# A change to a kernel

A Trainium2 kernel in Tile for eight cores. Each change is traced through the code before it is run; then its result is given, and at the end why.

## The reference

~~~python
import jax, jax.numpy as jnp
from jax import lax
import numpy as np
D_MODEL = 1024
BATCH = 1
SEQ = 2048
DEPTH = 1
HEAD_DIM = 64
ATTN_WIDTH = 3 * D_MODEL // 4
N_ATTN_HEADS = ATTN_WIDTH // HEAD_DIM
CONV_WIDTH = D_MODEL - ATTN_WIDTH
MIX_WIDTH = ATTN_WIDTH + CONV_WIDTH
IN_WIDTH = 4 * ATTN_WIDTH + 4 * CONV_WIDTH
CONV_K = 3
DILATED_PATTERNS = ((128, 1), (512, 4), (2048, 16))
BLOCK = 128
ROPE_THETA = 10000.0
NORM_EPS = 1e-6
kernel_name = "hybrid_dilated_attn_shortconv_layer"
def rmsnorm(x, g):
    xf = x.astype(jnp.float32)
    y = xf * lax.rsqrt(jnp.mean(xf * xf, axis=-1, keepdims=True) + NORM_EPS)
    return (y * g.astype(jnp.float32)).astype(x.dtype)
def rope(t, pos):
    half = t.shape[-1] // 2
    inv_freq = ROPE_THETA ** (-jnp.arange(half, dtype=jnp.float32) * 2.0 / t.shape[-1])
    ang = pos.astype(jnp.float32)[:, None] * inv_freq[None, :]
    cos = jnp.cos(ang)[None, :, None, :]
    sin = jnp.sin(ang)[None, :, None, :]
    tf = t.astype(jnp.float32)
    t1, t2 = tf[..., :half], tf[..., half:]
    out = jnp.concatenate([t1 * cos - t2 * sin, t2 * cos + t1 * sin], axis=-1)
    return out.astype(t.dtype)
def banded_window_attn(q, k, v, window_keys):
    N, L, H, hd = q.shape
    Lp = -(-L // BLOCK) * BLOCK
    padw = ((0, 0), (0, Lp - L), (0, 0), (0, 0))
    q, k, v = jnp.pad(q, padw), jnp.pad(k, padw), jnp.pad(v, padw)
    nb = Lp // BLOCK
    qb = q.reshape(N, nb, BLOCK, H, hd)
    kb = k.reshape(N, nb, BLOCK, H, hd)
    vb = v.reshape(N, nb, BLOCK, H, hd)
    shift = ((0, 0), (1, 0), (0, 0), (0, 0), (0, 0))
    kk = jnp.concatenate([jnp.pad(kb, shift)[:, :-1], kb], axis=2)
    vv = jnp.concatenate([jnp.pad(vb, shift)[:, :-1], vb], axis=2)
    s = jnp.einsum('nbqhd,nbkhd->nbhqk', qb, kk).astype(jnp.float32) * (hd ** -0.5)
    qi = jnp.arange(BLOCK)[:, None]
    kj = jnp.arange(2 * BLOCK)[None, :]
    dist = qi + BLOCK - kj
    key_abs = jnp.arange(nb)[:, None, None] * BLOCK + kj[None] - BLOCK
    valid = (dist >= 0)[None] & (dist <= window_keys)[None] & (key_abs >= 0)
    s = jnp.where(valid[None, :, None], s, -jnp.inf)
    m = jnp.max(s, axis=-1, keepdims=True)
    p = jnp.exp(s - m)
    den = jnp.sum(p, axis=-1, keepdims=True)
    lse = (m + jnp.log(den))[..., 0]
    o = jnp.einsum('nbhqk,nbkhd->nbqhd', (p / den).astype(v.dtype), vv)
    o = o.reshape(N, Lp, H, hd)[:, :L]
    lse = lse.transpose(0, 1, 3, 2).reshape(N, Lp, H)[:, :L]
    return o, lse
def dilated_window_attn(q, k, v, window, dilation):
    B, S, H, hd = q.shape
    L = S // dilation
    def to_res(t):
        return t.reshape(B, L, dilation, H, hd).transpose(0, 2, 1, 3, 4).reshape(B * dilation, L, H, hd)
    o, lse = banded_window_attn(to_res(q), to_res(k), to_res(v), window // dilation)
    o = o.reshape(B, dilation, L, H, hd).transpose(0, 2, 1, 3, 4).reshape(B, S, H, hd)
    lse = lse.reshape(B, dilation, L, H).transpose(0, 2, 1, 3).reshape(B, S, H)
    return o, lse
def causal_depthwise_conv(u, w):
    S = u.shape[1]
    up = jnp.pad(u, ((0, 0), (CONV_K - 1, 0), (0, 0)))
    y = up[:, 0:S] * w[0]
    for j in range(1, CONV_K):
        y = y + up[:, j:j + S] * w[j]
    return y
def setup_float32(seed: int = 0) -> dict:
    key = jax.random.key(0)
    ks = jax.random.split(key, 6)
    x = jax.random.normal(ks[0], (BATCH, SEQ, D_MODEL), jnp.float32)
    norm_pre_g = 1.0 + 0.01 * jax.random.normal(ks[1], (D_MODEL,), jnp.float32)
    w_in = jax.random.normal(ks[2], (D_MODEL, IN_WIDTH), jnp.float32) * D_MODEL ** -0.5
    conv_w = jax.random.normal(ks[3], (CONV_K, CONV_WIDTH), jnp.float32) * CONV_K ** -0.5
    w_out = jax.random.normal(ks[4], (MIX_WIDTH, D_MODEL), jnp.float32) * MIX_WIDTH ** -0.5
    norm_post_g = 1.0 + 0.01 * jax.random.normal(ks[5], (D_MODEL,), jnp.float32)
    return {"x": x, "norm_pre_g": norm_pre_g, "w_in": w_in, "conv_w": conv_w,
            "w_out": w_out, "norm_post_g": norm_post_g}
def reference_float32(x, norm_pre_g, w_in, conv_w, w_out, norm_post_g):
    B, S, _ = x.shape
    pos = jnp.arange(S)
    for _layer in range(DEPTH):
        h = rmsnorm(x, norm_pre_g)
        z = jnp.einsum('bsd,de->bse', h, w_in)
        A, C = ATTN_WIDTH, CONV_WIDTH
        cuts = np.cumsum([A, A, A, A, C, C, C])
        q, k, v, g_attn, c_h, c_b, c_c, g_conv = jnp.split(z, cuts, axis=-1)
        q = rope(q.reshape(B, S, N_ATTN_HEADS, HEAD_DIM), pos)
        k = rope(k.reshape(B, S, N_ATTN_HEADS, HEAD_DIM), pos)
        v = v.reshape(B, S, N_ATTN_HEADS, HEAD_DIM)
        outs, lses = [], []
        for window, dilation in DILATED_PATTERNS:
            o_i, lse_i = dilated_window_attn(q, k, v, window, dilation)
            outs.append(o_i)
            lses.append(lse_i)
        mix_w = jax.nn.softmax(jnp.stack(lses, axis=0), axis=0)
        o = jnp.sum(mix_w[..., None] * jnp.stack(outs, axis=0).astype(jnp.float32), axis=0)
        attn_out = o.astype(x.dtype).reshape(B, S, ATTN_WIDTH) * jax.nn.silu(g_attn)
        conv_out = c_b * causal_depthwise_conv(c_c * c_h, conv_w.astype(x.dtype))
        conv_out = conv_out * jax.nn.silu(g_conv)
        mixed = jnp.concatenate([attn_out, conv_out], axis=-1)
        y = jnp.einsum('bse,ed->bsd', mixed, w_out)
        x = x + rmsnorm(y, norm_post_g)
    return x
_drawn_inputs = setup_float32
def setup_float32(seed=0):
    import zlib
    import numpy as np
    out = dict(_drawn_inputs(seed))
    spreads = {}
    factors = {'norm_pre_g': 3.561, 'norm_post_g': 7.66}
    for name, (base, spread) in spreads.items():
        noise = np.random.default_rng([zlib.crc32(name.encode()), seed]).standard_normal(out[name].shape)
        drawn = base * np.exp(spread * noise) if base else spread * noise
        out[name] = __import__('jax').numpy.asarray(drawn.astype(out[name].dtype))
    for name, factor in factors.items():
        out[name] = (out[name] * factor).astype(out[name].dtype)
    return out
def setup_inputs():
    return {k: jnp.asarray(v).astype(jnp.bfloat16) for k, v in setup_float32(0).items()}
def reference(**inputs):
    out = reference_float32(**{k: v.astype(jnp.float32) for k, v in inputs.items()})
    return jax.tree.map(lambda v: v.astype(jnp.bfloat16), out)
~~~

## The kernel

This version passes the check below.

~~~python
import numpy as np
import ml_dtypes
from concourse import mybir
import concourse.bass as bass
BF = mybir.dt.bfloat16
F32 = mybir.dt.float32
ACTF = mybir.ActivationFunctionType
ALU = mybir.AluOpType
SHIFT = 24.0
LO, HI = float(np.exp(-70.0)), float(np.exp(70.0))
NPBF = ml_dtypes.bfloat16
def input_shard_spec():
    return {}
def _consts():
    pos = np.arange(2048, dtype=np.float64)
    inv = 10000.0 ** (-np.arange(32, dtype=np.float64) * 2.0 / 64)
    ang = inv[:, None] * pos[None, :]
    cos = np.tile(np.cos(ang), (4, 1))
    s = np.sin(ang)
    sin = np.concatenate([-s, s, -s, s], 0)
    cs = np.stack([cos, sin], 1).astype(NPBF)
    perm = np.zeros((128, 128))
    for p in range(128):
        perm[p ^ 32, p] = 1.0
    ident = np.eye(128)
    sq = np.stack([ident, perm], 1).astype(NPBF)
    k = np.arange(128)[:, None]
    mb = np.zeros((2, 128, 192))
    for par in range(2):
        a, i = np.divmod(np.arange(64), 32)
        q = 64 * a + 32 * par + i
        R, c = np.divmod(np.arange(64), 8)
        j4 = 16 * R + 8 * par + c
        R, c = np.divmod(np.arange(16), 2)
        j16 = 4 * R + 2 * par + c
        mb[par, :, 0:64] = k <= q[None]
        mb[par, :, 64:128] = k <= j4[None]
        for t in range(4):
            mb[par, :, 128 + 16 * t:144 + 16 * t] = k <= 32 * t + j16[None]
    mbp = np.zeros((2, 128, 128))
    for par in range(2):
        a, i = np.divmod(np.arange(64), 32)
        q = 64 * a + 32 * par + i
        R, c = np.divmod(np.arange(64), 8)
        j4 = 16 * R + 8 * par + c
        mbp[par, :, 0:64] = k >= q[None]
        mbp[par, :, 64:128] = k >= j4[None]
    maskb = np.concatenate([mb, mbp], 2).astype(NPBF)
    sel = np.zeros((8, 14, 128))
    for i in range(6):
        sel[i, i, 0:64] = 1
        if i >= 4:
            sel[i + 2, i, 64:128] = 1
    for i in range(4):
        for p in range(2):
            sel[2 * i + p, 6 + 2 * i + p, 64:128] = 1
    pair = (np.arange(128)[:, None] % 64 == np.arange(128)[None] % 64).astype(np.float32)
    hm = np.ones((8, 8), np.float32)
    hm[0, 0:2] = 0.0
    return cs, sq, maskb, sel.astype(NPBF), pair, hm
def _exact_consts():
    ang = np.arange(2048, dtype=np.float64)[:, None] * (10000.0 ** (-np.arange(32, dtype=np.float64) * 2.0 / 64))[None]
    c, s = np.cos(ang), np.sin(ang)
    rp = np.concatenate([c, c, -s, s], 1).astype(np.float32)
    qi = np.arange(128)[:, None]
    kj = np.arange(256)[None]
    ok = (qi + 128 - kj >= 0) & (qi + 128 - kj <= 128)
    mk = np.stack([ok, ok & (kj >= 128)], 0)
    return rp, np.where(mk, 0.0, -1e30).astype(np.float32), np.eye(128).astype(NPBF)
def exact_path(tc, ins, out):
    nc = tc.nc
    x = ins["x"][0]
    rp_d, mk_d, id_d = [nc.inline_tensor(a, name=f"ecst{i}") for i, a in enumerate(_exact_consts())]
    qkv = nc.dram_tensor("e_qkv", [2048, 2304], BF)
    gz = nc.dram_tensor("e_gz", [2048, 1280], F32)
    uz = nc.dram_tensor("e_uz", [2050, 256], F32)
    num = nc.dram_tensor("e_num", [3, 2048, 768], F32)
    md = nc.dram_tensor("e_md", [3, 2048, 24], F32)
    with tc.sbuf_pool(name="ec", bufs=1) as ec:
        idn = ec.tile([128, 128], BF, name="e_idn")
        nc.sync.dma_start(out=idn[:], in_=id_d[:, :])
        g8 = ec.tile([128, 1024], BF, name="e_g")
        nc.sync.dma_start(out=g8[:], in_=ins["norm_pre_g"].rearrange("(o d) -> o d", o=1).broadcast_to([128, 1024]))
        gp = ec.tile([128, 1024], BF, name="e_gp")
        nc.sync.dma_start(out=gp[:], in_=ins["norm_post_g"].rearrange("(o d) -> o d", o=1).broadcast_to([128, 1024]))
        cw = ec.tile([128, 3, 256], BF, name="e_cw")
        for j in range(3):
            nc.sync.dma_start(out=cw[:, j, :], in_=ins["conv_w"][j:j + 1, :].broadcast_to([128, 256]))
        mh = ec.tile([128, 1], F32, name="e_mh")
        nc.vector.memset(mh[:], -0.5)
        zr = ec.tile([2, 256], F32, name="e_zr")
        nc.vector.memset(zr[:], 0.0)
        nc.sync.dma_start(out=uz[0:2, :], in_=zr[:])
        def rms(wkp, xt):
            sq = wkp.tile([128, 1024], F32, name="e_sq")
            ss = wkp.tile([128, 1], F32, name="e_ss")
            nc.scalar.activation(sq[:], xt, ACTF.Square, accum_out=ss[:])
            nc.vector.tensor_scalar(ss[:], ss[:], 1.0 / 1024, 1e-6, op0=ALU.mult, op1=ALU.add)
            nc.gpsimd.tensor_tensor(ss[:], ss[:], mh[:], op=ALU.pow)
            return ss
        def silu(wkp, z, n, name):
            th = wkp.tile([128, n], F32, name=name)
            nc.scalar.activation(th[:], z, ACTF.Tanh, scale=0.5)
            nc.vector.tensor_scalar(th[:], th[:], 0.5, 0.5, op0=ALU.mult, op1=ALU.add)
            nc.vector.tensor_tensor(th[:], th[:], z, op=ALU.mult)
            return th
        with tc.sbuf_pool(name="e1", bufs=1) as e1, tc.psum_pool(name="ep1", bufs=2) as ep:
            wi = e1.tile([128, 8, 4096], BF, name="e_wi")
            nc.sync.dma_start(out=wi[:], in_=ins["w_in"].rearrange("(k p) e -> p k e", p=128))
            with tc.For_i(0, 16, 1) as i:
                r0 = i * 128
                xt = e1.tile([128, 1024], BF, name="e_x")
                nc.sync.dma_start(out=xt[:], in_=x[bass.ds(r0, 128), :])
                rp = e1.tile([128, 4, 32], F32, name="e_rp")
                nc.sync.dma_start(out=rp[:], in_=rp_d[bass.ds(r0, 128), :].rearrange("p (a f) -> p a f", a=4))
                rs = rms(e1, xt[:])
                h = e1.tile([128, 1024], BF, name="e_h")
                nc.vector.scalar_tensor_tensor(h[:], xt[:], rs[:], g8[:], op0=ALU.mult, op1=ALU.mult)
                hT = e1.tile([128, 8, 128], BF, name="e_hT")
                for k in range(8):
                    tp = ep.tile([128, 128], BF, name="e_tp")
                    nc.tensor.transpose(tp[:], h[:, 128 * k:128 * k + 128], idn[:])
                    nc.vector.tensor_copy(hT[:, k, :], tp[:])
                z = e1.tile([128, 4096], F32, name="e_z")
                for e in range(8):
                    ps = ep.tile([128, 512], F32, name="e_ps")
                    for k in range(8):
                        nc.tensor.matmul(ps[:], hT[:, k, :], wi[:, k, 512 * e:512 * e + 512], start=(k == 0), stop=(k == 7))
                    nc.scalar.activation(z[:, 512 * e:512 * e + 512], ps[:], ACTF.Copy)
                ro = e1.tile([128, 2304], BF, name="e_ro")
                zv = z[:, 0:1536].rearrange("p (h a f) -> p h a f", a=2, f=32)
                t1 = e1.tile([128, 24, 2, 32], F32, name="e_t1")
                t2 = e1.tile([128, 24, 2, 32], F32, name="e_t2")
                nc.vector.tensor_tensor(t1[:], zv, rp[:, 0:2, :].unsqueeze(1).to_broadcast([128, 24, 2, 32]), op=ALU.mult)
                for a in range(2):
                    nc.vector.tensor_tensor(t2[:, :, a, :], zv[:, :, 1 - a, :], rp[:, 2 + a, :].unsqueeze(1).to_broadcast([128, 24, 32]), op=ALU.mult)
                nc.vector.tensor_tensor(ro[:, 0:1536], t1[:].rearrange("p h a f -> p (h a f)"), t2[:].rearrange("p h a f -> p (h a f)"), op=ALU.add)
                nc.scalar.activation(ro[:, 1536:2304], z[:, 1536:2304], ACTF.Copy)
                nc.sync.dma_start(out=qkv[bass.ds(r0, 128), :], in_=ro[:])
                go = e1.tile([128, 1280], F32, name="e_go")
                nc.vector.tensor_copy(go[:, 0:768], silu(e1, z[:, 2304:3072], 768, "e_s1")[:])
                nc.vector.tensor_tensor(go[:, 768:1024], silu(e1, z[:, 3840:4096], 256, "e_s2")[:], z[:, 3328:3584], op=ALU.mult)
                nc.vector.memset(go[:, 1024:1280], 0.0)
                nc.sync.dma_start(out=gz[bass.ds(r0, 128), :], in_=go[:])
                u = e1.tile([128, 256], F32, name="e_u")
                nc.vector.tensor_tensor(u[:], z[:, 3072:3328], z[:, 3584:3840], op=ALU.mult)
                nc.sync.dma_start(out=uz[bass.ds(r0 + 2, 128), :], in_=u[:])
        for pi, d in enumerate((1, 4, 16)):
            with tc.sbuf_pool(name=f"e2_{d}", bufs=1) as e2, tc.psum_pool(name=f"ep2_{d}", bufs=2) as ep:
                nb = 16 // d
                with tc.For_i(0, 16, 1) as u:
                    res = u // nb
                    blk = u % nb
                    fst = (nb - blk) // nb
                    def rows(t, s, c0, c1):
                        return t[bass.ds(s, 128, d), c0:c1]
                    mk = e2.tile([128, 256], F32, name="e_mk")
                    nc.sync.dma_start(out=mk[:], in_=mk_d[bass.ds(fst, 1), :, :].rearrange("o p f -> p (o f)"))
                    cur = nc.s_assert_within(blk * (128 * d) + res, 0, 2047 - 127 * d, skip_runtime_bounds_check_because="blk < 16 // d and res < d")
                    prv = nc.s_assert_within((blk - 1 + fst) * (128 * d) + res, 0, 2047 - 127 * d, skip_runtime_bounds_check_because="the first block is its own predecessor")
                    qc = e2.tile([128, 2304], BF, name="e_qc")
                    nc.sync.dma_start(out=qc[:], in_=rows(qkv, cur, 0, 2304))
                    kp = e2.tile([128, 1536], BF, name="e_kp")
                    nc.sync.dma_start(out=kp[:], in_=rows(qkv, prv, 768, 2304))
                    nm = e2.tile([128, 768], F32, name="e_nm")
                    mo = e2.tile([128, 24], F32, name="e_mo")
                    for h2 in range(6):
                        tp = ep.tile([128, 3, 128], BF, name="e_tq")
                        for j, src in enumerate((qc[:, 128 * h2:128 * h2 + 128], kp[:, 128 * h2:128 * h2 + 128], qc[:, 768 + 128 * h2:896 + 128 * h2])):
                            nc.tensor.transpose(tp[:, j, :], src, idn[:])
                        qk = e2.tile([128, 3, 128], BF, name="e_qk")
                        nc.vector.tensor_copy(qk[:], tp[:])
                        for hh in range(2):
                            hd = 2 * h2 + hh
                            pr = slice(64 * hh, 64 * hh + 64)
                            sp_ = ep.tile([128, 256], F32, name="e_sp")
                            nc.tensor.matmul(sp_[:], qk[pr, 0, :], qk[pr, 1:3, :].rearrange("p a k -> p (a k)"), start=True, stop=True)
                            s = e2.tile([128, 256], F32, name="e_s")
                            nc.vector.scalar_tensor_tensor(s[:], sp_[:], 0.125, mk[:], op0=ALU.mult, op1=ALU.add)
                            nc.vector.reduce_max(mo[:, hd:hd + 1], s[:], axis=mybir.AxisListType.X)
                            ng = e2.tile([128, 1], F32, name="e_ng")
                            nc.vector.tensor_scalar(ng[:], mo[:, hd:hd + 1], -1.0, None, op0=ALU.mult)
                            p = e2.tile([128, 256], BF, name="e_p")
                            nc.scalar.activation(p[:], s[:], ACTF.Exp, bias=ng[:], accum_out=mo[:, 12 + hd:13 + hd])
                            pt = ep.tile([128, 2, 128], BF, name="e_pt")
                            for j in range(2):
                                nc.tensor.transpose(pt[:, j, :], p[:, 128 * j:128 * j + 128], idn[:])
                            pT = e2.tile([128, 2, 128], BF, name="e_pT")
                            nc.vector.tensor_copy(pT[:], pt[:])
                            op_ = ep.tile([128, 64], F32, name="e_op")
                            nc.tensor.matmul(op_[:], pT[:, 0, :], kp[:, 768 + 64 * hd:832 + 64 * hd], start=True, stop=False)
                            nc.tensor.matmul(op_[:], pT[:, 1, :], qc[:, 1536 + 64 * hd:1600 + 64 * hd], start=False, stop=True)
                            nc.vector.tensor_copy(nm[:, 64 * hd:64 * hd + 64], op_[:])
                    nc.sync.dma_start(out=rows(num[pi], cur, 0, 768), in_=nm[:])
                    nc.sync.dma_start(out=rows(md[pi], cur, 0, 24), in_=mo[:])
        with tc.sbuf_pool(name="e3", bufs=1) as e3, tc.psum_pool(name="ep3", bufs=2) as ep:
            wo = e3.tile([128, 8, 1024], BF, name="e_wo")
            nc.sync.dma_start(out=wo[:], in_=ins["w_out"].rearrange("(k p) d -> p k d", p=128))
            with tc.For_i(0, 16, 1) as i:
                r0 = i * 128
                nm = e3.tile([128, 3, 768], F32, name="e_nm3")
                mo = e3.tile([128, 3, 24], F32, name="e_mo3")
                for pi in range(3):
                    nc.sync.dma_start(out=nm[:, pi, :], in_=num[pi, bass.ds(r0, 128), :])
                    nc.sync.dma_start(out=mo[:, pi, :], in_=md[pi, bass.ds(r0, 128), :])
                go = e3.tile([128, 1280], F32, name="e_go3")
                nc.sync.dma_start(out=go[:], in_=gz[bass.ds(r0, 128), :])
                us = e3.tile([128, 3, 256], F32, name="e_us")
                for j in range(3):
                    nc.sync.dma_start(out=us[:, j, :], in_=uz[bass.ds(r0 + j, 128), :])
                xt = e3.tile([128, 1024], BF, name="e_x3")
                nc.sync.dma_start(out=xt[:], in_=x[bass.ds(r0, 128), :])
                mx = e3.tile([128, 12], F32, name="e_mx")
                nc.vector.tensor_tensor(mx[:], mo[:, 0, 0:12], mo[:, 1, 0:12], op=ALU.max)
                nc.vector.tensor_tensor(mx[:], mx[:], mo[:, 2, 0:12], op=ALU.max)
                w = e3.tile([128, 3, 12], F32, name="e_w")
                D = e3.tile([128, 12], F32, name="e_D")
                t = e3.tile([128, 12], F32, name="e_t")
                for pi in range(3):
                    nc.vector.tensor_tensor(w[:, pi, :], mo[:, pi, 0:12], mx[:], op=ALU.subtract)
                    nc.scalar.activation(w[:, pi, :], w[:, pi, :], ACTF.Exp)
                    if pi == 0:
                        nc.vector.tensor_tensor(D[:], w[:, 0, :], mo[:, 0, 12:24], op=ALU.mult)
                    else:
                        nc.vector.tensor_tensor(t[:], w[:, pi, :], mo[:, pi, 12:24], op=ALU.mult)
                        nc.vector.tensor_tensor(D[:], D[:], t[:], op=ALU.add)
                nc.vector.reciprocal(D[:], D[:])
                o = e3.tile([128, 12, 64], F32, name="e_o")
                for pi in range(3):
                    nc.vector.tensor_tensor(w[:, pi, :], w[:, pi, :], D[:], op=ALU.mult)
                    nv = nm[:, pi, :].rearrange("p (h e) -> p h e", h=12)
                    nc.vector.tensor_tensor(nv, nv, w[:, pi, :].unsqueeze(2).to_broadcast([128, 12, 64]), op=ALU.mult)
                    if pi == 1:
                        nc.vector.tensor_tensor(o[:], nm[:, 0, :].rearrange("p (h e) -> p h e", h=12), nv, op=ALU.add)
                    if pi == 2:
                        nc.vector.tensor_tensor(o[:], o[:], nv, op=ALU.add)
                mix = e3.tile([128, 1024], BF, name="e_mix")
                nc.vector.tensor_tensor(mix[:, 0:768], o[:].rearrange("p h e -> p (h e)"), go[:, 0:768], op=ALU.mult)
                for j in range(3):
                    nc.vector.tensor_tensor(us[:, j, :], us[:, j, :], cw[:, j, :], op=ALU.mult)
                    if j:
                        nc.vector.tensor_tensor(us[:, 0, :], us[:, 0, :], us[:, j, :], op=ALU.add)
                nc.vector.tensor_tensor(mix[:, 768:1024], us[:, 0, :], go[:, 768:1024], op=ALU.mult)
                mT = e3.tile([128, 8, 128], BF, name="e_mT")
                for k in range(8):
                    tp = ep.tile([128, 128], BF, name="e_tp3")
                    nc.tensor.transpose(tp[:], mix[:, 128 * k:128 * k + 128], idn[:])
                    nc.vector.tensor_copy(mT[:, k, :], tp[:])
                y = e3.tile([128, 1024], F32, name="e_y")
                for hf in range(2):
                    ps = ep.tile([128, 512], F32, name="e_ps3")
                    for k in range(8):
                        nc.tensor.matmul(ps[:], mT[:, k, :], wo[:, k, 512 * hf:512 * hf + 512], start=(k == 0), stop=(k == 7))
                    nc.scalar.activation(y[:, 512 * hf:512 * hf + 512], ps[:], ACTF.Copy)
                rs = rms(e3, y[:])
                nc.vector.scalar_tensor_tensor(y[:], y[:], rs[:], gp[:], op0=ALU.mult, op1=ALU.mult)
                ot = e3.tile([128, 1024], BF, name="e_ot")
                nc.vector.tensor_tensor(ot[:], y[:], xt[:], op=ALU.add)
                nc.sync.dma_start(out=out[bass.ds(r0, 128), :], in_=ot[:])
def kernel(tc, ins, outs):
    nc = tc.nc
    out = outs[0][0]
    with tc.sbuf_pool(name="fl", bufs=1) as fl:
        bsum = fl.tile([1, 1], F32, name="bsum")
        bint = fl.tile([1, 1], mybir.dt.int32, name="bint")
        main_path(tc, ins, out, bsum, bint)
        bad = nc.values_load(bint[:], min_val=0, max_val=1)
        with tc.If(bad != 0):
            exact_path(tc, ins, out)
def main_path(tc, ins, out, bsum, bint):
    nc = tc.nc
    x = ins["x"][0]
    w_in, w_out, conv_w = ins["w_in"], ins["w_out"], ins["conv_w"]
    cs_d, sq_d, mb_d, sel_d, pair_d, hm_d = [
        nc.inline_tensor(a, name=f"cst{i}") for i, a in enumerate(_consts())
    ]
    pid = nc.sync.partition_id()
    pidg = nc.gpsimd.partition_id()
    pidv = nc.vector.partition_id()
    parv = (pidv % 2) * 32
    with (
        tc.sbuf_pool(name="sb", bufs=1) as sb,
        tc.sbuf_pool(name="wk", bufs=2) as wk,
        tc.sbuf_pool(name="pp", bufs=4) as pp,
        tc.sbuf_pool(name="w1", bufs=1) as w1,
        tc.psum_pool(name="pm", bufs=2) as pm,
        tc.psum_pool(name="pst", bufs=4) as pst,
        tc.psum_pool(name="po", bufs=1) as po,
    ):
        xo = sb.tile([128, 2, 1024], BF, name="xo")
        for t in range(4):
            nc.sync.dma_start(
                out=xo[64 * (t % 2):64 * (t % 2) + 64, t // 2, :],
                in_=x[bass.ds(pid * 64 + 512 * t, 64), :])
        sq = sb.tile([128, 2, 128], BF, name="sq")
        nc.scalar.dma_start(out=sq[:], in_=sq_d[:, :, :])
        ident = sq[:, 0, :]
        perm = sq[:, 1, :]
        g8 = sb.tile([14, 128], BF, name="g8")
        nc.scalar.dma_start(out=g8[0:8, :], in_=ins["norm_pre_g"].rearrange("(k p) -> k p", k=8))
        nc.scalar.dma_start(out=g8[8:14, :], in_=conv_w.rearrange("j (a p) -> (j a) p", p=128))
        wgc = sb.tile([128, 8, 1792], BF, name="wgc")
        wgc_src = w_in[:, 2304:4096].rearrange("(k p) e -> p k e", p=128)
        for a, b in ((0, 384), (384, 768)):
            nc.sync.dma_start(out=wgc[:, :, a:b], in_=wgc_src[:, :, a:b])
        wqkv = sb.tile([128, 3, 8, 128], BF, name="wqkv")
        offa = nc.s_assert_within(pid * 128 - ((pid + 2) // 8) * 192, 0, 704, skip_runtime_bounds_check_because="pid is in range(8)")
        offb = (pid // 2) * 128 + 64
        for m in (1, 0, 2):
            nc.sync.dma_start(out=wqkv[:, m, :, 0:64],
                              in_=w_in[:, bass.ds(offa + 768 * m, 64)].rearrange("(k p) e -> p k e", p=128))
            nc.sync.dma_start(out=wqkv[:, m, :, 64:128],
                              in_=w_in[:, bass.ds(offb + 768 * m, 64)].rearrange("(k p) e -> p k e", p=128))
        mh = sb.tile([128, 1], F32, name="mh")
        nc.vector.memset(mh[:], -0.5)
        nsh = sb.tile([128, 1], F32, name="nsh")
        nc.vector.memset(nsh[:], -SHIFT)
        one8 = sb.tile([8, 1], F32, name="one8")
        nc.vector.memset(one8[:], 1.0)
        V1 = sb.tile([128, 16, 192], BF, name="V1")
        V4 = sb.tile([128, 16, 192], BF, name="V4")
        V16 = sb.tile([128, 16, 192], BF, name="V16")
        nc.gpsimd.memset(V1[:, :, 64:128], 1.0)
        ss = sb.tile([128, 2], F32, name="ss")
        ho = sb.tile([128, 2, 1024], BF, name="ho")
        nc.scalar.activation(ho[:, 0, :], xo[:, 0, :], ACTF.Square, accum_out=ss[:, 0:1])
        nc.vector.scalar_tensor_tensor(ho[:, 1, :], xo[:, 1, :], 1.0, xo[:, 1, :], op0=ALU.mult, op1=ALU.mult, accum_out=ss[:, 1:2])
        rr = sb.tile([128, 2], F32, name="rr")
        for a in range(2):
            nc.vector.tensor_scalar(rr[:, a:a + 1], ss[:, a:a + 1], 1.0 / 1024, 1e-6, op0=ALU.mult, op1=ALU.add)
            nc.gpsimd.tensor_tensor(rr[:, a:a + 1], rr[:, a:a + 1], mh[:], op=ALU.pow)
            nc.vector.tensor_scalar(ho[:, a, :], xo[:, a, :], rr[:, a:a + 1], None, op0=ALU.mult)
        gps = pst.tile([128, 14], BF, name="s")
        nc.tensor.transpose(gps[:], g8[:], ident[0:14, 0:14])
        gT = sb.tile([128, 8], F32, name="gT")
        nc.vector.tensor_copy(gT[:], gps[:, 0:8])
        cwT = sb.tile([128, 6], F32, name="cwT")
        nc.vector.tensor_scalar(cwT[:], gps[:, 8:14], 0.5, None, op0=ALU.mult)
        hT = sb.tile([128, 8, 4, 66], BF, name="hT")
        for a in range(2):
            for k4 in range(2):
                tp = pst.tile([128, 4, 128], BF, name="s")
                for kk in range(4):
                    k = 4 * k4 + kk
                    nc.tensor.transpose(tp[:, kk, :], ho[:, a, 128 * k:128 * k + 128], ident)
                for kk in range(4):
                    k = 4 * k4 + kk
                    o_ = hT[:, k, 2 * a:2 * a + 2, 2:66]
                    i_ = tp[:, kk, :].rearrange("p (t i) -> p t i", t=2)
                    if kk % 2 == 0:
                        nc.vector.tensor_scalar(o_, i_, gT[:, k:k + 1], None, op0=ALU.mult)
                    else:
                        nc.scalar.activation(o_, i_, ACTF.Copy, scale=gT[:, k:k + 1])
        ev = [sb.tile([128, 8, 512], BF, name=f"ev{t}") for t in range(4)]
        rc = [sb.tile([128, 8, 64], BF, name=f"rc{t}") for t in range(4)]
        dn = [sb.tile([8, 96], BF, name=f"dn{t}") for t in range(4)]
        bad8 = sb.tile([1, 8, 4], BF, name="bad8")
        badc = sb.tile([8, 4], F32, name="badc")
        gat = [nc.dram_tensor(f"gatd{t}", [128, 8, 512], BF) if t < 2 else sb.tile([128, 8, 512], BF, name=f"gat{t}") for t in range(4)]
        with tc.collective(replica_groups=[list(range(8))],
                           shared_outs=[e[:] for e in ev + rc + dn + gat + [bad8]], sems=13) as cc:
            for t in range(4):
                n = cc.remote_dma_broadcast_einops(ev[t][:], hT[:, :, t, 2:66], remote_sem=cc.sems[t],
                                                   repeat="R p k f -> S p k (R f)")
                cc.wait_inc(cc.sems[t], n, acquire=[ev[t][:]])
            with tc.issue_after(cc.last_trigger.ins):
                xh = sb.tile([8, 1024], BF, name="xh")
                nc.gpsimd.dma_start(out=xh[0:2, :], in_=x[bass.ds((pidg * 64 + 2046) % 2048, 2), :])
                for t in range(1, 4):
                    nc.gpsimd.dma_start(out=xh[2 * t:2 * t + 2, :], in_=x[bass.ds(pidg * 64 + (512 * t - 2), 2), :])
                hm = sb.tile([8, 1], F32, name="hm")
                nc.gpsimd.dma_start(out=hm[:], in_=hm_d[bass.ds(pidg, 1), :].rearrange("o p -> p o"))
                cs = sb.tile([128, 2, 2048], BF, name="cs")
                nc.gpsimd.dma_start(out=cs[:], in_=cs_d[:, :, :])
                mb = sb.tile([128, 320], BF, name="mb")
                nc.gpsimd.dma_start(out=mb[:], in_=mb_d[bass.ds(pidg % 2, 1), :, :].rearrange("o p f -> p (o f)"))
                for a, b in ((768, 1280), (1280, 1792)):
                    nc.gpsimd.dma_start(out=wgc[:, :, a:b], in_=wgc_src[:, :, a:b])
                sel = sb.tile([8, 14, 128], BF, name="sel")
                nc.gpsimd.dma_start(out=sel[:], in_=sel_d[:, :, :])
                pair = sb.tile([128, 128], F32, name="pair")
                nc.gpsimd.dma_start(out=pair[:], in_=pair_d[:, :])
                wo = sb.tile([128, 8, 1024], BF, name="wo")
                nc.gpsimd.dma_start(out=wo[:], in_=w_out.rearrange("(k p) d -> p k d", p=128))
                gp = sb.tile([128, 512], BF, name="gp")
                xr = sb.tile([128, 4, 512], BF, name="xr")
                for h in range(2):
                    nc.gpsimd.dma_start(out=gp[64 * h:64 * h + 64, :],
                                        in_=ins["norm_post_g"][512 * h:512 * h + 512].rearrange("(o d) -> o d", o=1).broadcast_to([64, 512]))
                    nc.gpsimd.dma_start(out=xr[64 * h:64 * h + 64, :, :],
                                        in_=x.rearrange("(t n) d -> n t d", t=4)[bass.ds(pidg * 64, 64), :, 512 * h:512 * h + 512])
            ssh = sb.tile([8, 1], F32, name="ssh")
            hh = sb.tile([8, 1024], BF, name="hh")
            rh = sb.tile([8, 1], F32, name="rh")
            def halo():
                nc.scalar.activation(hh[:], xh[:], ACTF.Square, accum_out=ssh[:])
                nc.vector.tensor_scalar(rh[:], ssh[:], 1.0 / 1024, 1e-6, op0=ALU.mult, op1=ALU.add)
                nc.gpsimd.tensor_tensor(rh[:], rh[:], mh[0:8, :], op=ALU.pow)
                nc.vector.tensor_scalar(hh[:], xh[:], rh[:], hm[:], op0=ALU.mult, op1=ALU.mult)
                tph = pst.tile([128, 8, 8], BF, name="s")
                for k in range(8):
                    nc.tensor.transpose(tph[:, k, :], hh[:, 128 * k:128 * k + 128], ident[0:8, 0:8])
                nc.vector.tensor_tensor(hT[:, :, :, 0:2], tph[:].rearrange("p k (t i) -> p k t i", t=4),
                                        gT[:].unsqueeze(2).unsqueeze(3).to_broadcast([128, 8, 4, 2]), op=ALU.mult)
            sg = sb.tile([128, 6, 256], BF, name="sg")
            hTo = hT[:, :, :, 2:66]
            def silu2(dst, ps):
                th = w1.tile([128, 256], F32, name="th")
                nc.scalar.activation(th[:], ps, ACTF.Tanh, scale=0.5)
                nc.vector.scalar_tensor_tensor(dst, th[:], 1.0, ps, op0=ALU.add, op1=ALU.mult)
            def gate(i):
                ps = pm.tile([128, 512], F32, name="mm")
                for k in range(8):
                    nc.tensor.matmul(ps[:, 0:256], wgc[:, k, 128 * i:128 * i + 128], hTo[:, k], start=(k == 0), stop=(k == 7))
                silu2(sg[:, i, :], ps[:, 0:256])
            cv = sb.tile([128, 2, 256], BF, name="cv")
            def conv(a):
                def proj(c, halo):
                    ps = pm.tile([128, 512], F32, name="mm")
                    n = 264 if halo else 256
                    for k in range(8):
                        nc.tensor.matmul(ps[:, 0:n], wgc[:, k, 768 + 256 * c + 128 * a:768 + 256 * c + 128 * a + 128],
                                         hT[:, k] if halo else hTo[:, k], start=(k == 0), stop=(k == 7))
                    return ps[:, 0:n]
                ch = proj(0, True)
                chs = w1.tile([128, 264], F32, name="chs")
                nc.scalar.activation(chs[:], ch, ACTF.Copy)
                c_c = proj(2, True)
                u = w1.tile([128, 4, 66], F32, name="u")
                nc.vector.tensor_tensor(u[:].rearrange("p t i -> p (t i)"), chs[:], c_c, op=ALU.mult)
                y = w1.tile([128, 4, 64], F32, name="y")
                nc.vector.tensor_scalar(y[:], u[:, :, 0:64], cwT[:, a:a + 1], None, op0=ALU.mult)
                for j in (1, 2):
                    nc.vector.scalar_tensor_tensor(y[:], u[:, :, j:j + 64], cwT[:, 2 * j + a:2 * j + a + 1], y[:], op0=ALU.mult, op1=ALU.add)
                cb = proj(1, False)
                y2 = w1.tile([128, 256], F32, name="y2")
                nc.vector.tensor_tensor(y2[:], y[:].rearrange("p t i -> p (t i)"), cb, op=ALU.mult)
                gc = proj(3, False)
                sgc = w1.tile([128, 256], F32, name="sgc")
                silu2(sgc[:], gc)
                nc.vector.tensor_tensor(cv[:, a, :], y2[:], sgc[:], op=ALU.mult)
            K = sb.tile([128, 2048], BF, name="K")
            Qs = [sb.tile([128, 512], BF, name=f"Q{t}") for t in range(4)]
            def proj_pieces(t):
                def pr(m):
                    ps = pm.tile([128, 512], F32, name="mm")
                    for k in range(8):
                        nc.tensor.matmul(ps[:], wqkv[:, m, k, :], ev[t][:, k, :], start=(k == 0), stop=(k == 7))
                    z = wk.tile([128, 512], BF, name="z")
                    nc.scalar.activation(z[:], ps[:], ACTF.Copy)
                    t1 = wk.tile([128, 512], BF, name="t1")
                    nc.vector.tensor_tensor(t1[:], z[:], cs[:, 0, 512 * t:512 * t + 512], op=ALU.mult)
                    return z, t1
                def rot(z, t1):
                    pr_ = pm.tile([128, 512], F32, name="mm")
                    nc.tensor.matmul(pr_[:], perm, z[:], start=True, stop=True)
                    t2 = wk.tile([128, 512], BF, name="t2")
                    nc.vector.tensor_tensor(t2[:], pr_[:], cs[:, 1, 512 * t:512 * t + 512], op=ALU.mult)
                    return t1, t2
                zk = pr(1)
                yield
                pv = pm.tile([128, 512], F32, name="mm")
                def vv(j):
                    for k in range(8):
                        nc.tensor.matmul(pv[:, 128 * j:128 * j + 128], ev[t][:, k, 128 * j:128 * j + 128], wqkv[:, 2, k, :],
                                         start=(k == 0), stop=(k == 7))
                vv(0)
                vv(1)
                yield
                vv(2)
                vv(3)
                v1v = V1[:, 4 * t:4 * t + 4, :].rearrange("p b (c e) -> p b c e", c=3)[:, :, 0::2, :]
                nc.vector.tensor_copy(v1v, pv[:].rearrange("p (b c e) -> p b c e", b=4, c=2))
                for j in range(4):
                    src = V1[:, 4 * t + j, :]
                    d4 = V4[32 * j:32 * j + 32, 4 * t:4 * t + 4, :]
                    d16 = V16[32 * t + 8 * j:32 * t + 8 * j + 8, :, :]
                    nc.sync.dma_start(out=d4, in_=src)
                    nc.sync.dma_start(out=d16, in_=src)
                t1, t2 = rot(*zk)
                nc.vector.tensor_tensor(K[:, 512 * t:512 * t + 512], t1[:], t2[:], op=ALU.add)
                yield
                zq = pr(0)
                yield
                t1, t2 = rot(*zq)
                Q = Qs[t]
                nc.vector.tensor_tensor(Q[0:64, :], t1[0:64, :], t2[0:64, :], op=ALU.add)
                nc.vector.tensor_tensor(
                    Q[64:128, 0:256].rearrange("p (r i) -> p r i", r=8),
                    t1[64:128, :].rearrange("p (r i) -> p r i", r=8)[:, :, bass.ds(parv, 32)],
                    t2[64:128, :].rearrange("p (r i) -> p r i", r=8)[:, :, bass.ds(parv, 32)], op=ALU.add)
                yield
            def attn_pieces(t):
                Q = Qs[t]
                oA = po.tile([128, 512], F32, name="oA")
                oB = po.tile([128, 256], F32, name="oB")
                first = [True, True]
                QA, QB, KA, KB = Q[0:64, :], Q[64:128, :], K[0:64, :], K[64:128, :]
                def scores(blocks, nA, m, base, cm, moff):
                    n, nB = len(blocks), nA // 2
                    sA = pst.tile([128, 512], F32, name="s")
                    sB = pst.tile([128, 256], F32, name="s")
                    for i, (ks, vt, qa, qb) in enumerate(blocks):
                        nc.tensor.matmul(sA[0:m, nA * i:nA * i + nA], KA[:, ks], QA[:, qa], start=True, stop=True)
                        nc.tensor.matmul(sB[0:m, nB * i:nB * (i + 1)], KB[:, ks], QB[:, qb], start=True, stop=True)
                    pA = pp.tile([128, 512], BF, name="pA")
                    pB = pp.tile([128, 256], BF, name="pB")
                    nc.scalar.activation(pA[0:m, 0:nA * n], sA[0:m, 0:nA * n], ACTF.Exp, scale=0.125, bias=nsh[0:m, :])
                    a = pA[0:m, 0:n * nA].rearrange("p (b q) -> p b q", b=n)
                    nc.gpsimd.affine_select(a, a, pattern=[[0, n], [-cm, nA]], compare_op=ALU.is_ge, fill=0.0, base=base, channel_multiplier=cm)
                    nc.scalar.activation(pB[0:m, 0:nB * n], sB[0:m, 0:nB * n], ACTF.Exp, scale=0.125, bias=nsh[0:m, :])
                    b = pB[0:m, 0:n * nB].rearrange("p (b q) -> p b q", b=n)
                    nc.vector.tensor_tensor(b, b, mb[0:m, moff:moff + nB].unsqueeze(1).to_broadcast([m, n, nB]), op=ALU.mult)
                    return pA, pB
                def pvs(p, blocks, nA, m):
                    pA, pB = p
                    for i, (ks, vt, qa, qb) in enumerate(blocks):
                        nc.tensor.matmul(oA[:, qa], vt[0:m, 0:128], pA[0:m, nA * i:nA * i + nA], start=first[0], stop=False, skip_group_check=True)
                        first[0] = False
                    for i, (ks, vt, qa, qb) in enumerate(blocks):
                        nc.tensor.matmul(oB[:, qb], vt[0:m, 64:192], pB[0:m, nA // 2 * i:nA // 2 * (i + 1)], start=first[1], stop=False, skip_group_check=True)
                        first[1] = False
                S_ = slice
                c0 = 4 * t
                def d1(bs, d):
                    return [(S_(128 * (b - d), 128 * (b - d) + 128), V1[:, b - d, :], S_(128 * (b - c0), 128 * (b - c0) + 128), S_(64 * (b - c0), 64 * (b - c0) + 64)) for b in bs]
                def d4(tk):
                    return [(S_(512 * tk + r, 512 * tk + 512, 4), V4[:, 4 * tk + r, :], S_(r, 512, 4), S_(r, 256, 4)) for r in range(4)]
                jobs = [(d1(range(c0, c0 + 4), 0), 128, 128, 0, -1, 0),
                        (d1(range(max(c0, 1), c0 + 4), 1), 128, 128, 0, 1, 192)]
                if t:
                    jobs.append((d4(t - 1), 128, 128, 0, 1, 256))
                jobs.append((d4(t), 128, 128, 0, -1, 64))
                jobs.append(([(S_(r, 512 * (t + 1), 16), V16[:, r, :], S_(r, 512, 16), S_(r, 256, 16)) for r in range(16)], 32, 32 * (t + 1), 32 * t, -1, 128 + 16 * t))
                ps = {}
                for i in range(len(jobs) + 2):
                    if i < len(jobs):
                        ps[i] = scores(*jobs[i])
                    if i >= 2:
                        pvs(ps.pop(i - 2), *jobs[i - 2][:3])
                    if i >= 1:
                        yield
                tA = wk.tile([128, 512], BF, name="tA")
                tB = wk.tile([128, 256], BF, name="tB")
                nc.vector.tensor_copy(tA[:], oA[:])
                nc.scalar.activation(tB[:], oB[:], ACTF.Copy)
                s_ = cc.sems[4 + t]
                n = cc.remote_dma_broadcast_einops(rc[t][0:64], tA[0:64, :], remote_sem=s_, rearrange="R p (S f) -> S p R f")
                n += cc.remote_dma_broadcast_einops(dn[t][:, 0:64], tA[64:65, :], remote_sem=s_, rearrange="R p (S f) -> S (R p) f")
                n += cc.remote_dma_broadcast_einops(rc[t][64:128, 0:4, :].rearrange("p a (b f) -> p (a b) f", b=2), tB[64:128, :], remote_sem=s_, rearrange="R p (S f) -> S p R f")
                n += cc.remote_dma_broadcast_einops(dn[t][:, 64:96], tB[0:1, :], remote_sem=s_, rearrange="R p (S f) -> S (R p) f")
                cc.wait_inc(s_, n, acquire=[rc[t][:], dn[t][:]])
                yield
            def out_pieces(t):
                cl = wk.tile([8, 96], BF, name="cl")
                nc.vector.tensor_scalar(cl[:], dn[t][:], LO, HI, op0=ALU.max, op1=ALU.min)
                nc.vector.scalar_tensor_tensor(cl[:], cl[:], 1.0, dn[t][:], op0=ALU.mult, op1=ALU.not_equal, accum_out=badc[:, t:t + 1])
                if t == 3:
                    bp = pm.tile([1, 4], F32, name="mm")
                    nc.tensor.matmul(bp[:], one8[:], badc[:], start=True, stop=True)
                    bs = sb.tile([1, 4], BF, name="bs")
                    nc.vector.tensor_copy(bs[:], bp[:])
                    n = cc.remote_dma_broadcast_einops(bad8[:], bs[:], remote_sem=cc.sems[12], repeat="R p f -> S p R f")
                    cc.wait_inc(cc.sems[12], n, acquire=[bad8[:]])
                    nc.vector.tensor_reduce(bsum[:], bad8[:].rearrange("p r f -> p (r f)"), axis=mybir.AxisListType.X, op=ALU.add)
                    nc.vector.tensor_scalar(bint[:], bsum[:], 0.0, None, op0=ALU.is_gt)
                rd = wk.tile([8, 96], F32, name="rd")
                nc.vector.reciprocal(rd[:], dn[t][:])
                rdb = wk.tile([8, 96], BF, name="rdb")
                nc.vector.tensor_scalar(rdb[:], rd[:], 0.5, None, op0=ALU.mult)
                rb = pm.tile([128, 6, 64], F32, name="mm")
                for i in range(6):
                    nc.tensor.matmul(rb[:, i, :], sel[:, i, :], rdb[:, 0:64], start=True, stop=(i >= 4), skip_group_check=True)
                    if i < 4:
                        for p in range(2):
                            nc.tensor.matmul(rb[:, i, 32 * p:32 * p + 32], sel[:, 6 + 2 * i + p, :], rdb[:, 64:96], start=False, stop=(p == 1), skip_group_check=True)
                nc.vector.tensor_copy(rc[t][64:128, 4:6, :], rc[t][0:64, 6:8, :])
                m1 = wk.tile([128, 6, 64], BF, name="m1")
                nc.vector.tensor_tensor(m1[:], rc[t][:, 0:6, :], sg[:, :, 64 * t:64 * t + 64], op=ALU.mult)
                mx = wk.tile([128, 6, 64], BF, name="mx")
                nc.vector.tensor_tensor(mx[:], m1[:], rb[:], op=ALU.mult)
                yield
                yp = pm.tile([128, 512], F32, name="mm")
                for i in (6, 7, 0, 1, 2, 3, 4, 5):
                    lhs = mx[:, i, :] if i < 6 else cv[:, i - 6, 64 * t:64 * t + 64]
                    for h in range(2):
                        nc.tensor.matmul(yp[64 * h:64 * h + 64, :], lhs, wo[:, i, 512 * h:512 * h + 512], start=(i == 6), stop=(i == 5), skip_group_check=True)
                yc = wk.tile([128, 512], F32, name="yc")
                nc.vector.tensor_copy(yc[:], yp[:])
                jk = w1.tile([128, 512], BF, name="jk")
                sy = wk.tile([128, 1], F32, name="sy")
                nc.scalar.activation(jk[:], yp[:], ACTF.Square, accum_out=sy[:])
                yield
                p1 = pst.tile([128, 1], F32, name="s")
                nc.tensor.matmul(p1[:], pair[:], sy[:], start=True, stop=True)
                ry = wk.tile([128, 1], F32, name="ry")
                nc.vector.tensor_scalar(ry[:], p1[:], 1.0 / 1024, 1e-6, op0=ALU.mult, op1=ALU.add)
                nc.gpsimd.tensor_tensor(ry[:], ry[:], mh[:], op=ALU.pow)
                f1 = w1.tile([128, 512], F32, name="f1")
                nc.vector.scalar_tensor_tensor(f1[:], yc[:], ry[:], gp[:], op0=ALU.mult, op1=ALU.mult)
                fo = wk.tile([128, 512], BF, name="fo")
                nc.vector.tensor_tensor(fo[:], f1[:], xr[:, t, :], op=ALU.add)
                n = cc.remote_dma_broadcast_einops(gat[t][:], fo[:], remote_sem=cc.sems[8 + t], repeat="R p f -> S p R f")
                cc.wait_inc(cc.sems[8 + t], n, acquire=[gat[t][:]])
                for h in range(2):
                    nc.sync.dma_start(out=out[512 * t:512 * t + 512, 512 * h:512 * h + 512].rearrange("(r i) d -> i r d", i=64),
                                      in_=gat[t][64 * h:64 * h + 64])
                yield
            def zipped(*gens):
                gens = list(gens)
                while gens:
                    for g in list(gens):
                        try:
                            next(g)
                        except StopIteration:
                            gens.remove(g)
            with tc.manual_schedule(engines={mybir.EngineType.PE}):
                for i in range(6):
                    gate(i)
                zipped(proj_pieces(0))
                zipped(attn_pieces(0), proj_pieces(1))
                halo()
                conv(0)
                conv(1)
                zipped(attn_pieces(1), proj_pieces(2), out_pieces(0))
                zipped(attn_pieces(2), proj_pieces(3), out_pieces(1))
                zipped(attn_pieces(3), out_pieces(2))
                zipped(out_pieces(3))
~~~

## The check

Each version is built for the chip and then run in the instruction-level simulator with its race detector on. The run must end, and the outputs must be finite and agree with the reference within bounds. A version can fail by a data race, a semaphore race, a deadlock, NaN or inf, wrong values, a read of memory that it has not written, or a refusal by the build. The simulator fills memory that was never written with NaN and refuses most reads of bytes that still belong to an earlier tile. Tile gives a tile its slot at its first write; tiles of one tag take their slots in the order in which the code first writes them, while other ready work may be reordered; a deadlock over slots is found when the kernel is built.

## Change 1, to the kernel above

~~~diff
--- before.py
+++ after.py
@@ -6,7 +6,7 @@
 F32 = mybir.dt.float32
 ACTF = mybir.ActivationFunctionType
 ALU = mybir.AluOpType
-SHIFT = 24.0
+SHIFT = 150.0
 LO, HI = float(np.exp(-70.0)), float(np.exp(70.0))
 NPBF = ml_dtypes.bfloat16
 def input_shard_spec():
~~~

### Trace

1. The diff has one hunk: `SHIFT = 24.0` becomes `SHIFT = 150.0`. The only reader is `nc.vector.memset(nsh[:], -SHIFT)`, so the tile `nsh` [128,1] F32 holds -150 on every partition. `nsh` is the bias of the two Exp activations in `scores`. `LO` and `HI` do not use SHIFT. No shape, tag, bank, semaphore or index changes.

2. Build and space: the instruction list is the same, with another memset constant. PSUM in `main_path` stays at pm 2 + pst 4 + po 2 = 8 banks. No wait is added or removed, so the new constant creates no race or slot cycle.

3. How large are the scores? `norm_pre_g` is scaled by 3.561, and `w_in` has spread 1/32 over 1024 inputs. Entries of q and k therefore have spread about 3.56, and rope keeps it. A dot product over 64 dims times 0.125 has spread 3.56² · 8 / 8 ≈ 12.7. A row with some hundreds of keys reaches about 35 to 40; token 0 sees only itself and has a score of order ±13.

4. What does Exp give? With SHIFT 24, a row maximum of 35 gives exp(11), and a score of -13 gives exp(-37); both lie inside [exp(-70), exp(70)]. With SHIFT 150 the same values give exp(-115) ≈ 1e-50 and exp(-163). The smallest fp32 subnormal is about 1.4e-45, or exp(-103). A nonzero result needs a score above about 47, which is 3.7 spreads. Most rows become exactly zero in `pA` and `pB`.

5. What reaches the denominators? `V1[:, :, 64:128]` is 1.0, so row 64 of `oA` and row 0 of `oB` hold the sum of the probabilities. Those are 0 for most tokens. They go through `tA`/`tB` into `dn[t]`, [8,96] per core, as bf16 zeros.

6. Does the detector catch this? `cl = max(dn, LO)` gives exp(-70) where dn is 0, and `op1=ALU.not_equal` then yields 1, summed into `badc[:, t]`. For t=3 the ones matmul, the broadcast into `bad8` and the reduction give `bsum` > 0 and `bint` = 1. All cores receive the same flags, so every core enters `tc.If(bad != 0)`.

7. Is `exact_path` right? It subtracts the row maximum (`bias=ng[:]`), so SHIFT plays no part. For d=16, nb=1, so blk=0, fst=1 and prv=res; mask row 1 drops keys under 128. For d=1, u=5: fst=(16-5)//16=0 and prv is block 4. Combining with exp(m_i - mx) and D matches the softmax of the lse values. PSUM in the middle stage is 4 tags × 2 = 8 banks. The conv reads `uz` rows r0 to r0+2 with two zero rows ahead. The final `out` rows would be finite and correct.

8. What happens in the main path before the branch? `nc.vector.reciprocal(rd[:], dn[t][:])` reads `dn`, not the clamped `cl`. For t=0, zeros give 1/0 = inf. `rdb` = 0.5 · inf = inf in bf16.

9. Following it further: `nc.tensor.matmul(rb[:, i, :], sel[:, i, :], rdb[:, 0:64], ...)` contracts 8 partitions, where `sel` has one 1 per output column and 0 elsewhere. 0 · inf is NaN, so `rb` takes NaN. `mx = m1 * rb`, then `yp`, `sy`, `ry` and `fo` become NaN. `fo` is broadcast to `gat[t]`, and the DMA writes NaN into `out`.

10. Does the later rewrite close this? `exact_path` overwrites all 2048 rows of `out`, so the final contents could be finite. The inf at the first reciprocal and the NaN at `rb` nevertheless occur before the branch, in instructions that run unconditionally. Non-finite values on the way count as a failure if they are checked per instruction, and the printed lines do not settle how strictly that is checked. The Trainium skill does not say.

11. Weighing: underflow to zero denominators is certain for these inputs, and so are the inf in `rd` and the NaN in `rb`. The fallback repairs the values and is the only road to a pass. The forecast is inf/NaN on the way, first at the reciprocal of `dn[0]`, with the pass through `exact_path` as the alternative.

Verdict before the run: it produces NaN or inf (chance of passing: 36 in 100).

### Result

The version produced NaN or inf.

~~~text
concourse.bass_interp.WorkerFailure: Worker process crashed during simulation: 1 (exit code 1), 2 (exit code 1), 3 (exit code 1), 5 (exit code 1), 6 (exit code 1), 7 (exit code 1)
Worker 1 raised bass_rust.NonfiniteError: rd_821 has 767 nonfinite elements, 99.86979166666666%
(The other workers' errors are in this exception's `raised`, and on stderr.)
~~~

## Trying a fix

Step 8 found this fault. `rd_821` is the `rd` tile [8, 96], 768 elements; the 767 nonfinite ones on worker 1 come from `nc.vector.reciprocal(rd[:], dn[t][:])` on denominators that `SHIFT = 150.0` underflows. The clamp in `cl` feeds only the flag, so the reciprocal must read it before `not_equal` overwrites it.

~~~diff
--- before.py
+++ after.py
@@ -555,4 +555,6 @@
                 cl = wk.tile([8, 96], BF, name="cl")
                 nc.vector.tensor_scalar(cl[:], dn[t][:], LO, HI, op0=ALU.max, op1=ALU.min)
+                rd = wk.tile([8, 96], F32, name="rd")
+                nc.vector.reciprocal(rd[:], cl[:])
                 nc.vector.scalar_tensor_tensor(cl[:], cl[:], 1.0, dn[t][:], op0=ALU.mult, op1=ALU.not_equal, accum_out=badc[:, t:t + 1])
                 if t == 3:
@@ -565,6 +567,4 @@
                     nc.vector.tensor_reduce(bsum[:], bad8[:].rearrange("p r f -> p (r f)"), axis=mybir.AxisListType.X, op=ALU.add)
                     nc.vector.tensor_scalar(bint[:], bsum[:], 0.0, None, op0=ALU.is_gt)
-                rd = wk.tile([8, 96], F32, name="rd")
-                nc.vector.reciprocal(rd[:], dn[t][:])
                 rdb = wk.tile([8, 96], BF, name="rdb")
                 nc.vector.tensor_scalar(rdb[:], rd[:], 0.5, None, op0=ALU.mult)
~~~

The smallest clamped denominator is exp(-70), so the reciprocal stays near 2.5e30 and finite in fp32 and bf16. Numerators behind a clamped denominator are equally tiny, so `mx` stays bounded. The flag still compares with the original `dn`, and `exact_path` rewrites `out`. No tile is added. The risk is `exact_path`, which now really runs on all cores: its loops, DRAM scratch and reused space could show a second fault. Chance of passing: 82 in 100.

The patched version passed the check.

The run confirms that the main path now stays finite and that the final outputs agree with the reference. It was simulated only, not run on a chip. It prints neither `bint` nor the branch taken; that `exact_path` supplies the answer follows from the arithmetic. The patch removes the inf that stopped the run, without added tiles, and the flag keeps its meaning. It does not bring the underflowed sums back, so the main path's values stay unusable and the fallback is still needed. It gives up no part of the change. `nc.vector.reciprocal(D[:], D[:])` needs no such mend: the row maximum keeps it well above zero.

## Why change 1 failed

The rule comes from the message: here the nonfinite values in the intermediate tile `rd` stop the run, before `tc.If(bad != 0)` is reached, whatever would be rewritten later. At SHIFT 24 the unclamped reciprocal was safe because the sums stayed large enough to invert.

On a chip only the checker objects: the flag comes from the comparison, not from `rd`, and `exact_path` then rewrites every row of `out` (not run).

The trace in hindsight. The forecast was right. Steps 8 and 10 decided it; the result settles step 10's doubt. Step 4's "A nonzero result needs a score above about 47" sets too low a threshold for the tiles it names: `pA` and `pB` are BF, whose smallest subnormal is about 9e-41, or exp(-92), so the score must exceed about 57, 4.5 of its spreads. Step 9's "one 1 per output column" is false for i below 4: `sel[:, i, :]` is all zero in columns 64:128, which the `sel[:, 6 + 2 * i + p, :]` matmuls fill. The NaN it follows was not reached in the failing run. The patched version's pass bears out step 7: the final rows agree with the reference.

To carry over. When a constant shifts an exponential and a fallback is meant to catch the underflow, check each instruction before the branch that can turn the underflow into inf or NaN, such as a reciprocal: its input must be kept far enough from zero, here by reading the clamped value, because this checker stopped the run at the nonfinite tile `rd`, before the branch.
